# A change to a kernel

A Trainium2 kernel in raw Bass. Each change is traced through the code before it is run; then its result is given, and at the end why.

## The inputs

From the reference program:

~~~python
D_MODEL = 1024
BATCH = 1
SEQ = 256
DEPTH = 2
N_MIXERS = 2
MLA_HEADS = 8
MLA_Q_RANK = 384
MLA_KV_RANK = 256
MLA_NOPE_DIM = 128
MLA_ROPE_DIM = 64
MLA_V_DIM = 128
ROPE_THETA = 10000.0
MOBA_HEADS = 8
MOBA_HEAD_DIM = D_MODEL // MOBA_HEADS
MOBA_BLOCK = 256
MOBA_TOP_K = 3
REL_BUCKETS = 32
REL_MAX_DISTANCE = 1024
D_FF = 4 * D_MODEL
Q_BLOCK = 128
RMS_EPS = 1e-6
N_MLA_LAYERS = (DEPTH + 1) // 2
N_MOBA_LAYERS = DEPTH // 2
DEPTH_2 = 1
GRID_W = 64
CTX_LEN = 256
EPS = 1e-6
NA_HEADS = 8
HEAD_DIM = 64
NA_WIDTH = NA_HEADS * HEAD_DIM
NA_ROWS = 8
NA_COLS = 16
SSD_HEADS = 8
SSD_HEAD_DIM = 64
SSD_WIDTH = SSD_HEADS * SSD_HEAD_DIM
SSD_GROUPS = 2
SSD_STATE = 128
SSD_CONV = 3
SSD_CHUNK = 128
GN = SSD_GROUPS * SSD_STATE
XBC_WIDTH = SSD_WIDTH + 2 * GN
MIX_WIDTH = NA_WIDTH + SSD_WIDTH
IN_WIDTH = 3 * NA_WIDTH + SSD_WIDTH + XBC_WIDTH + 2 * SSD_HEADS
D_FF_2 = 2816
FFN_CONV = 3
_drawn_inputs = setup_inputs
def setup_inputs(seed=0):
    out = dict(first_inputs(seed))
    for name, value in second_inputs(seed + 1).items():
        if name != "x":
            out[name + "_2"] = value
    return out
def setup_inputs(seed=0):
    import zlib
    import numpy as np
    out = dict(_drawn_inputs(seed))
    spreads = {}
    factors = {'mla_q_a_norm': 5.154,
     'mla_kv_a_norm': 3.461,
     'mla_q_nope_norm': 5.835,
     'mla_q_rope_norm': 8.0,
     'mla_k_nope_norm': 7.248,
     'mla_k_rope_norm': 8.0,
     'moba_q_norm': 8.0,
     'moba_k_norm': 8.0,
     'ctx_2': 5.284,
     'ada_b_2': 4.563,
     'norm1_w_2': 3.671,
     'rpb_2': 8.0,
     'ssd_conv_b_2': 57.518,
     'a_log_2': 3.469,
     'ssd_d_2': 64.0,
     'ssd_norm_w_2': 5.502,
     'norm2_w_2': 3.37,
     'ffn_conv_b_2': 35.345}
    for name, (base, spread) in spreads.items():
        noise = np.random.default_rng([zlib.crc32(name.encode()), seed]).standard_normal(out[name].shape)
        drawn = base * np.exp(spread * noise) if base else spread * noise
        out[name] = __import__('jax').numpy.asarray(drawn.astype(out[name].dtype))
    for name, factor in factors.items():
        out[name] = (out[name] * factor).astype(out[name].dtype)
    return out
~~~

## The kernel

This version passes the check below. Parts that the changes do not touch are left out, as marked.

~~~python
import math
from contextlib import ExitStack
import numpy as np
import concourse.bass as bass
from concourse import mybir
F32 = mybir.dt.float32
F32R = mybir.dt.float32r
I32 = mybir.dt.int32
ALU = mybir.AluOpType
ACT = mybir.ActivationFunctionType
AX = mybir.AxisListType
P = 128
T = 256
D = 1024
# ... lines 15 to 30 left out
CONSTS = dict(ident=128, upto=256, since=256, after=128, before=128, ones=128, causal=384, grid=128, inv_freq=32)
# ... lines 32 to 34 left out
    at, out = 0, {}
# ... lines 36 to 40 left out
CA, RA, KA = starts(COLS), starts(ROWS), starts(CONSTS)
# ... lines 42 to 51 left out
SMALL = [("t5a", 6), ("h0", 4), ("t5b", 18), ("cT", 3), ("kpe", 1), ("qn", 4), ("qp", 2), ("kn", 4), ("att0", 24), ("m0", 4), ("d0", 4),
         ("h1", 4), ("q1", 4), ("k1", 4), ("att1", 24), ("m1", 4), ("d1", 4), ("hx", 4), ("dtrow", 1),
         ("cum", 1), ("cumcol", 1), ("later", 1), ("xsrow", 5), ("state", 2), ("cb", 2),
         ("nq", 2), ("nk", 2), ("na", 46), ("m2", 4), ("d2", 4)]
# ... lines 56 to 58 left out
    small, at = {}, 0
# ... lines 60 to 96 left out
GC, GU, RELEASED, SU = plan()
# ... lines 98 to 115 left out
    extra.update({2 * H - 2 + n: ("T", n) for n in range(2)})
    seq = [("S", 0), ("S", 1), ("G", 0)]
    for i in range(2 * H):
        seq.append(("P", i))
        if i in extra:
            seq.append(extra[i])
        if i + 2 < 2 * H:
            seq.append(("S", i + 2))
        if 2 <= i < H + 2:
            seq.append(("Y", i - 2))
        if i % 2 == 0 and i:
            seq.append(("O", i // 2 - 1))
    seq.append(("O", H - 1))
    units, n = {}, 0
    for kind, i in seq:
        if kind not in ("O", "Y"):
            units[(kind, i)] = n
            n += 1
    return seq, units
def spread(ap, at, n):
# ... lines 136 to 142 stand in the diff
            return stack.enter_context(nc.sbuf_tensor(name, shape, dt))
        def sem(name):
            return stack.enter_context(nc.semaphore(name))
        raw = sbuf("raw", [P, 2, SLOT])
        split = sbuf("split", [P, 2, 2, SLOT], F32R)
        acts = sbuf("acts", [P, 2, 2, 2048], F32R)
        x = sbuf("x", [P, 2, D])
        work = sbuf("work", [P, 6144])
        bias = sbuf("bias", [P, 4096])
        gates = sbuf("gates", [P, 2, D])
        arena = sbuf("arena", [P, 14336])
        cols = sbuf("cols", [P, CA[None]])
        rows = sbuf("rows", [P, RA[None]])
        consts = sbuf("consts", [P, KA[None]])
        stat = sbuf("stat", [P, 384])
        half = sbuf("half", [P, 48])
        posc = sbuf("posc", [P, 2], I32)
        post = sbuf("post", [P, 448], I32)
        t5c = sbuf("t5c", [P, 66])
        t5w = sbuf("t5w", [P, 2, 32], F32R)
# ... lines 163 to 167 left out
        def col(name, a=0, n=None):
            n = COLS[name] - a if n is None else n
            return cols[:, CA[name] + a:CA[name] + a + n]
        def row(name, a=0, n=None):
            n = ROWS[name] - a if n is None else n
            return rows[:, RA[name] + a:RA[name] + a + n]
        def const(name, a=0, n=None):
            n = CONSTS[name] - a if n is None else n
            return consts[:, KA[name] + a:KA[name] + a + n]
        def view(buf, at, *shape):
            n = int(np.prod(shape))
            flat = buf[:, at:at + n]
            if len(shape) == 1:
                return flat
            names = "abcd"[:len(shape)]
            return flat.rearrange(f"p ({' '.join(names)}) -> p {' '.join(names)}", **dict(zip(names, shape)))
        att = work[:, 0:4096]
        xn = view(work, 4096, 2, D)
        part = view(arena, 4096, 16, 512)
        ident = const("ident")
        q0 = view(arena, 0, 2, H * 192)
        kv = view(arena, 3072, 2, H * 256)
        qnT = view(arena, 7168, H, T)
        knT = view(arena, 9216, H, T)
        qpT = view(arena, 11264, 4, T)
        kpT = view(arena, 12288, T)
        kpe2 = view(arena, 12544, 2, 128)
        proj = view(arena, 7168, 2, 704)
        posb, t5d = bias[:, 3072:3520], bias[:, 3776:3808]
        qkv = view(arena, 0, 2, 3 * D)
        q1T = view(arena, 6144, H, T)
        k1T = view(arena, 8192, H, T)
        relu_t = view(arena, 0, 2, 512)
        square_t = view(arena, 1024, 2, 512)
        ctx = view(work, 0, 2, D)
        nqk = view(arena, 0, 2, 2 * NA)
# ... lines 204 to 210 stand in the diff
        xsr = view(arena, 9728, 2, NA)
# ... lines 212 to 222 stand in the diff
        h0T = view(work, 5120, 2, NA)
        gact = view(arena, 1024, 2, T)
        prod_t = view(arena, 2048, 2, T)
        final = arena[:, 8192:8192 + D]
        raw_down = view(arena, 4096, 2, D)
        split_down = acts[:, 1, :, 1024:2048]
        def t5_ind(b):
            return acts[:, 1, :, :].rearrange("p a b -> p (a b)")[:, 0:T5N]
        def t5_rows(b):
            at = 8576 if b % 2 else 0
            return arena[0:32, at:at + T5N]
        CTX0 = 1
        def ctx_term(n, kk):
            at = (12288 if n % 2 else 2048) + 512 * kk
            return arena[:, at:at + 512]
        def act_pair(which, k, a, n):
            return tuple(acts[:, which, p, k * T + a:k * T + a + n] for p in range(2))
# ... lines 240 to 246 stand in the diff
        gemm_ready, down_used = sem("gemm_ready"), sem("chunk_used")
        out_hi, hidden_hi, glu_taps = sem("head_out_hi_ready"), sem("hidden_hi_ready"), sem("glu_outer_taps")
        down_loaded = [sem(f"glu_down_loaded{i}") for i in range(2)]
        down_hi, down_lo, glu_used = sem("glu_down_hi"), sem("glu_down_lo"), sem("glu_down_used")
        act_hi, act_lo = sem("activation_hi_ready"), sem("activation_lo_ready")
        final_in, gates_in = sem("final_loaded"), sem("gates_loaded")
        t5_pos_sb, t5_inds, t5_evicted = sem("t5_params_loaded"), sem("t5_indicators"), sem("t5_evicted")
        t5_stored = [sem(f"t5_rows_stored{i}") for i in range(2)]
        t5_bias_in = sem("t5_bias_loaded")
        gemm_free = [sem(f"gemm_free{i}") for i in range(4)]
        small_ready = sem("small_ready")
        small_free = [sem(f"small_free{i}") for i in range(4)]
        dve_step, pool_step = sem("dve_step"), sem("pool_step")
        normed = sem("rows_normed")
        x_normed = [sem(f"x_normed{t}") for t in range(2)]
        x_added, x_sq = sem("gated_product_added"), sem("x_squares_summed")
        latents_normed, heads_normed = sem("latents_normed"), sem("heads_normed")
        sq_ready, sq_used = sem("squares_ready"), sem("squares_used")
        angles, rotations = sem("angles_ready"), sem("rotations_ready")
        max_ready, exp_done, probs_ready = sem("max_ready"), sem("exp_done"), sem("probs_ready")
# ... lines 267 to 279 left out
        def sbank(u):
            return ps[4 + u % 4]
# ... lines 282 to 285 left out
        def small_out(eng, u):
            eng.wait_ge(small_ready, u + 1)
        def small_gone(eng, u):
            eng.wait_ge(small_free[u % 4], u // 4 + 1)
# ... lines 290 to 312 left out
        def chunk_width(c):
            for name, n, _, _ in GEMMS:
                j = c - GC[name]
                if 0 <= j < n:
                    return weights[name].shape[2]
# ... lines 318 to 331 left out
        def _(sp):
            sp.dma_start(x[:, :, :], x_in).then_inc(x_in_sb, 16)
            def load(name, j, i=None, pitch=0):
                c = GC[name] + j
                w, at = weights[name], j
# ... lines 337 to 340 left out
            def load_all(name):
                for j in range(weights[name].shape[0]):
# ... lines 343 to 347 left out
            def load_mlp(name, turns, first=0):
# ... lines 349 to 351 left out
                for j in range(3 + 8 * turns, weights[name].shape[0]):
# ... lines 353 to 355 left out
            sp.dma_start(gates[:, :, :].rearrange("p a b -> p (a b)"), gates_dram).then_inc(gates_in, 16)
# ... lines 357 to 362 left out
            sp.dma_start(ctx, ctx_in).then_inc(ctx_in_sb, 16)
            load_mlp("mlp1", 3, 3)
            sp.wait_ge(ada_used, 24)
            sp.dma_start(bias[:, :], rpb_in).then_inc(rpb_loaded, 16)
# ... lines 367 to 376 left out
            def load_down(step, i=None):
                if i is not None or step >= 2:
                    sp.wait_ge(down_lo, step - 1 if i is None else 4 * i + (step - 1))
                w = weights["glu_down"]
# ... lines 381 to 402 left out
        def _(pool):
# ... lines 404 to 410 left out
            def ada_load(j, land):
                u = j % 2
                pool.dma_start(land[:, 2048 * u:2048 * u + 2048], weights["ada"][j]).then_inc(ada_in[u], 16)
# ... lines 414 to 418 left out
            for n in range(8):
                pool.wait_ge(ctx_terms, n + 1)
                pool.wait_ge(ada_used, n + 1)
                ada_load(n + 2, att)
                acc, t = part[:, 12 + n // 2, :], [ctx_term(n, kk) for kk in range(4)]
                sums = [(t[0], t[0], t[1]), (t[2], t[2], t[3])] + ([(t[0], t[0], t[2]), (acc, acc, t[0])] if n % 2
                                                                   else [(acc, t[0], t[2])])
                for m, (dst, a, b) in enumerate(sums):
                    if m > 1:
                        pool.wait_ge(pool_step, CTX0 + 7 * (n // 2) + 3 * (n % 2) + m)
                    pool.tensor_tensor(dst, a, b, ALU.add).then_inc(pool_step, 1)
            for j in (10, 11):
                pool.wait_ge(ada_used, j - 1)
                ada_load(j, att)
            roots(6, 8)
            pool.wait_ge(small_ready, SU["att1"] + 24)
            for j in (12, 13):
                ada_load(j, bias)
            roots(8, 10)
            for j in range(14, 24):
# ... lines 439 to 446 stand in the diff
            def small_start(u):
                if u >= 4:
                    pe.wait_ge(small_free[u % 4], u // 4)
            def gemm_start(u, i=None):
                if u >= 4:
                    pe.wait_ge(gemm_free[u % 4], u // 4 if i is None else i + u // 4)
            def weights_in(c, i=None, pitch=0):
                pe.wait_ge(lo_ready, c + 1 if i is None else pitch * i + (c + 1))
            def slot(c, kts, width):
                return tuple(split[:, c % 2, p, 0:kts * width].rearrange("p (k n) -> p k n", k=kts) for p in range(2))
            def product(out_, a, b, first, last):
                pe.matmul(out_, a[0], b[0], start=first, stop=False)
                pe.matmul(out_, a[0], b[1], start=False, stop=False)
                return pe.matmul(out_, a[1], b[0], start=False, stop=last)
            def flip(u, pieces, large=False):
                (gemm_start if large else small_start)(u)
                for at, src in pieces:
                    k, m = src.shape[0], src.shape[1]
                    ins = pe.transpose((gbank if large else sbank)(u)[0:m, at:at + k], src, ident[0:k, 0:k])
                ins.then_inc(gemm_ready if large else small_ready, 1)
# ... lines 467 to 683 left out
            def modulation_and_context(n):
                modulation(1, n)
                if n == 27:
                    pe.wait_ge(normed, 4)
                    for m in range(4):
                        flip(GU["hc"] + m, [(T * a + P * t, ctx[:, t, (2 * m + a) * P:(2 * m + a + 1) * P])
# ... lines 690 to 724 left out
            for j in range(2):
# ... lines 726 to 728 left out
                if j == 0:
                    gemm_gone(pe, GU["dt"])
                    small_start(SU["dtrow"])
                    for n in range(4):
                        ins = pe.transpose(sbank(SU["dtrow"])[:, 16 * n:16 * n + 16], cum[:, P * n:P * n + P],
                                           ident[0:16, 0:16])
# ... lines 735 to 742 left out
            def cumulative():
                pe.wait_ge(dA_ready, 1)
                u = SU["cum"]
# ... lines 746 to 751 left out
            def cumulative_columns():
                small_gone(pe, SU["cum"])
                u = SU["cumcol"]
                small_start(u)
                for n in range(4):
                    ins = pe.transpose(sbank(u)[:, 16 * n:16 * n + 16], cum[:, P * n:P * n + P], ident[0:16, 0:16])
# ... lines 758 to 778 left out
            def state_products():
                for g in range(2):
                    u = SU["cb"] + g
# ... lines 782 to 786 left out
            def window_cols():
                pe.wait_ge(nqk_ready, 1)
                for n in range(2):
                    flip(SU["nq"] + n, [(T * a + P * t, nqk[:, t, (2 * n + a) * P:(2 * n + a + 1) * P])
                                        for a in range(2) for t in range(2)])
                for n in range(2):
                    flip(SU["nk"] + n, [(T * a + P * t, nqk[:, t, NA + (2 * n + a) * P:NA + (2 * n + a + 1) * P])
# ... lines 794 to 799 left out
            for t in range(2):
                flip(SU["xsrow"] + 2 + t, [(P * f, xsT[:, f, T + t * P:T + (t + 1) * P]) for f in range(4)])
            for j in range(2):
                c, u = GC["k"] + j, GU["k"] + 3 * j
                rows_units(c, u, KD, 256, 256, both[:2])
                if j == 0:
                    flip(SU["xsrow"] + 4, [(P * (2 * t + g), BT[:, g, T + t * P:T + (t + 1) * P])
                                           for t in range(2) for g in range(2)])
                cols_unit(c, u + 2, (0, 1), (1, 1))
                if j == 0:
                    context_states()
                    state_products()
            rows_units(GC["z"], GU["z"], 4, 512, 512, both[:2], 2, between=window_cols)
            for u in range(SU["nq"], SU["nq"] + 4):
                small_gone(pe, u)
            for u in (GU["k"] + 2, GU["k"] + 5):
                gemm_gone(pe, u)
            for u in range(GU["v"], GU["v"] + 4):
                gemm_gone(pe, u)
            for u in range(2):
# ... lines 820 to 833 stand in the diff
                    pr = att[:, 1024 + 512 * (i % 2):1536 + 512 * (i % 2)]
                    flip(window_unit(kind, i), [(P * k, pr[:, P * k:P * k + P]) for k in range(4)])
                elif kind == "O":
                    u = pair_unit(i // 2)
                    a = 64 * (i % 2)
                    for t in range(2):
                        small_gone(pe, window_unit("P", 2 * i + t))
                    if i % 2 == 0:
                        gemm_start(u)
                    pt = view(att, 2048 + 1024 * (i % 2), 4, T)
                    for k in range(4):
                        val = (nv if k < 2 else ncv)[:, k % 2, i * 64:(i + 1) * 64]
                        ins = pe.matmul(gbank(u)[a:a + 64, 0:T], val, pt[:, k, :], start=k == 0, stop=k == 3)
# ... lines 847 to 859 stand in the diff
                        for u in (yu, yu + 1):
                            gemm_start(u)
                    pe.wait_ge(w_mat, i + 1)
                    wm = Wm[:, i % 2, :]
                    for t, parts in enumerate(([(0, 0), (384, 0), (512, 1)], [(128, 0), (256, 1), (640, 1)])):
                        for m, (at, tile) in enumerate(parts):
                            ins = pe.matmul(gbank(yu + t)[:, i * 64:(i + 1) * 64], wm[:, at:at + P],
                                            xsr[:, tile, i * 64:(i + 1) * 64], start=m == 0, stop=m == 2)
                        if i == H - 1:
                            ins.then_inc(gemm_ready, 1)
                    if i < H - 1:
                        ins.then_inc(y_used, 1)
                elif kind == "F":
                    t, d = i // 2, i % 2
                    u = window_unit(kind, i)
                    small_start(u)
                    for g in range(2):
                        ins = pe.matmul(sbank(u)[:, g * 256:(g + 1) * 256], CT[:, g, t * P:(t + 1) * P],
                                        h0T[:, d, g * 256:(g + 1) * 256], start=True, stop=True)
                    ins.then_inc(small_ready, 1)
# ... lines 880 to 921 left out
        def _(act):
            act.dma_start(post[:, :], t5_pos_in).then_inc(t5_pos_sb, 16)
            act.dma_start(t5c[:, :], t5_cols_in).then_inc(t5_pos_sb, 16)
            act.dma_start(consts[:, :], consts_in).then_inc(consts_in_sb, 16)
            for dst, src in ((cols[:, :], cols_in), (rows[:, :], rows_in),
                             (posc[:, :], pos_col_in)):
                act.dma_start(dst, src).then_inc(params_in, 16)
            def copy(out_, in_, scale=None):
                if scale is None:
                    return act.activation(out_, in_, ACT.Copy)
                return act.activation(out_, in_, ACT.Copy, scale=scale)
            def split_hi(c, i=None, pitch=0):
# ... lines 934 to 936 left out
                copy(split[:, c % 2, 0, 0:n], raw[:, c % 2, 0:n]).then_inc(hi_ready, 1)
# ... lines 938 to 942 left out
            def empty(u, dst, n=512, scale=None, a=0):
                gemm_out(act, u)
                src = gbank(u)[:, a:a + n]
                copy(dst, src, scale).then_inc(gemm_free[u % 4], 1)
            def small_empty(u, dst, n=512, scale=None):
                small_out(act, u)
                copy(dst, sbank(u)[:, 0:n], scale).then_inc(small_free[u % 4], 1)
            def pair(buf, n):
                return buf[:, 2 * n:2 * n + 2, 0:T]
            def halves(u, n=2, m=T):
                return sbank(u)[:, 0:n * m].rearrange("p (a b) -> p a b", a=n)
            def pair_empty(u, dst, scale=None):
                small_out(act, u)
                copy(dst, halves(u), scale).then_inc(small_free[u % 4], 1)
            def cols_hi(name, which=0, ns=range(4)):
                for n in ns:
# ... lines 959 to 963 left out
                    copy(tokens_of(which, 0, k, t), quarters_of(n)).then_inc(act_hi, 1)
            def two_hi(name, n, which=0):
                (gemm_gone if which else small_gone)(act, (GU if which else SU)[name] + n)
                copy(two_of(which, 0, n), value_of(name, n)).then_inc(act_hi, 1)
# ... lines 968 to 979 left out
            def norm_second_tile(root):
                act.wait_ge(roots_ready, root)
                copy(xn[:, 1, :], x[:, 1, :], stat[:, 1:2]).then_inc(x_normed[1], 1)
# ... lines 983 to 1011 left out
            def t5_evict(b):
                for n in range(6):
                    u = SU["t5b"] + 6 * (b - 1) + n if b else SU["t5a"] + n
                    small_out(act, u)
                    if b >= 2 and n == 0:
                        act.wait_ge(t5_stored[b % 2], 16 * (b // 2))
                    act.activation(t5_rows(b)[:, 512 * n:512 * (n + 1)], sbank(u)[0:32, :], ACT.Identity,
                                   bias=t5c[0:32, 65:66]).then_inc(small_free[u % 4], 1)
# ... lines 1020 to 1045 left out
            for n, fs in enumerate((2, 2, 1)):
                small_out(act, SU["cT"] + n)
                for f in range(fs):
                    k = 2 * n + f
                    ins = copy(acts[:, 1, 0, k * T:(k + 1) * T], sbank(SU["cT"] + n)[:, f * T:(f + 1) * T],
# ... lines 1051 to 1055 left out
            for name, dst, each, per in (("mla_uq", q0, 192, 2), ("mla_ukv", kv, 256, 4)):
                for m in range(8):
# ... lines 1058 to 1067 left out
                    copy(dst[:, t, 2 * each * p:2 * each * (p + 1)], gbank(u)[:, 0:2 * each])\
# ... lines 1069 to 1072 left out
            for n in range(4):
                pair_empty(SU["qn"] + n, pair(qnT, n), col("q_nope"))
            for n in range(2):
                pair_empty(SU["qp"] + n, pair(qpT, n))
            for n in range(4):
                pair_empty(SU["kn"] + n, pair(knT, n), col("k_nope"))
            used(GC["mla_ukv"] + 1)
            def causal_attention(name, count):
# ... lines 1081 to 1092 left out
                def head_out(h):
                    u = SU[name] + unit_c[("O", h)]
                    small_out(act, u)
                    copy(acts[:, 1, 0, h * T:(h + 1) * T], sbank(u)[:, 0:T]).then_inc(out_hi, 1)
# ... lines 1097 to 1111 left out
            def square_relu(name, beside=None, peel=0):
                def hidden(s, i=None):
# ... lines 1114 to 1122 left out
                    copy(hi, square_t[:, s % 2, :]).then_inc(hidden_hi, 1)
                mlp(name, 16, 3, hidden, beside, peel)
            project_and_cols("mla_o", "m0")
            def ctx_products(n, i=None):
# ... lines 1127 to 1132 left out
                for kk in range(4):
                    k = 4 * (j % 2) + kk
                    ins = copy(ctx_term(j, kk), att[:, 2048 * (j % 2) + 512 * kk:2048 * (j % 2) + 512 * (kk + 1)],
# ... lines 1136 to 1145 left out
            with act.Fori(0, 2) as i:
                for j in range(4):
                    used(c0 + j, i, 4)
                    for m in range(j - 1, j + 1) if j % 2 else ():
# ... lines 1150 to 1154 left out
                        copy(qkv[:, m % 2, bass.ds(i * 1024 + 512 * (m // 2), 512)], gbank(u)[:, :],
# ... lines 1156 to 1162 left out
            for n in range(4):
                pair_empty(SU["q1"] + n, pair(q1T, n), col("moba_q"))
            for n in range(4):
                pair_empty(SU["k1"] + n, pair(k1T, n), col("moba_k"))
# ... lines 1167 to 1206 left out
                    act.activation(y, y, ACT.Silu).then_inc(conv_act, 1)
            used(GC["q"])
            small_gone(act, SU["cumcol"])
            act.activation(stat[:, 320:384], stat[:, 256:320], ACT.Exp).then_inc(ecum_ready, 1)
            u = SU["later"]
            small_out(act, u)
            act.activation(tmp(7), sbank(u)[:, 0:64], ACT.Exp).then_inc(small_free[u % 4], 1)
            used(GC["q"] + 1)
            for n, dst in enumerate((xsr[:, 0], xsr[:, 1], cxsr[:, 0], cxsr[:, 1])):
                small_empty(SU["xsrow"] + n, dst)
            for j in range(2):
                if j == 0:
                    small_empty(SU["xsrow"] + 4, Bcr[:, :, :, :].rearrange("p a b c -> p (a b c)"))
                used(GC["k"] + j)
                u = GU["k"] + 3 * j + 2
                gemm_out(act, u)
                copy(nkT[:, 2 * j:2 * j + 2, T:2 * T], gbank(u)[:, :].rearrange("p (a b) -> p a b", a=2))\
                    .then_inc(gemm_free[u % 4], 1)
                if j == 0:
                    for d in range(2):
# ... lines 1227 to 1233 stand in the diff
            for t in range(2):
                u = GU["z"] + t
                gemm_out(act, u)
                act.activation(sz[:, t, :], gbank(u)[:, :], ACT.Silu).then_inc(gemm_free[u % 4], 1)
            def pair_out(p):
                u = pair_unit(p)
                gemm_out(act, u)
                copy(acts[:, 1, 0, p * T:(p + 1) * T], gbank(u)[:, 0:T]).then_inc(out_hi, 1)
            for i in range(2 * H + 1):
                if i < 2 * H:
                    u = window_unit("S", i)
                    act.wait_ge(max_ready, 2 * H + i + 1)
                    act.activation(att[:, 1024 + 512 * (i % 2):1536 + 512 * (i % 2)], sbank(u)[:, :], ACT.Exp,
                                   bias=stat[:, 56 + i % 2:57 + i % 2], accum_out=stat[:, 60 + i % 2:61 + i % 2])\
                        .then_inc(small_free[u % 4], 1)
                if 2 <= i < H + 2:
                    h = i - 2
                    small_gone(act, window_unit("G", h))
                    act.activation(E[h % 2], E[h % 2], ACT.Exp).then_inc(seg_exp, 1)
                if i:
                    h, t = (i - 1) // 2, (i - 1) % 2
                    u = window_unit("P", i - 1)
                    small_out(act, u)
                    copy(view(att, 2048 + 1024 * (h % 2), 4, T)[:, :, t * P:(t + 1) * P], halves(u, 4, P))\
                        .then_inc(small_free[u % 4], 1)
                if i >= 6 and i % 4 == 2:
                    pair_out(i // 4 - 1)
            for n in range(2):
                u = window_unit("T", n)
                small_out(act, u)
                for a in range(2):
                    k = 4 + 2 * n + a
                    ins = copy(acts[:, 1, 0, k * T:(k + 1) * T], sbank(u)[:, T * a:T * (a + 1)],
# ... lines 1267 to 1273 left out
            def glu(s, i=None):
                u, b, k = GU["glu"] + s, s % 2, 0 if i is None else i
                w = cols[:, bass.ds(12 * k + (CA["fconv_w"] + 3 * s + 1), 1)]
                bb = cols[:, bass.ds(4 * k + (CA["fconv_b"] + s), 1)]
# ... lines 1278 to 1284 left out
                copy(acts[:, 1, 0, 512 * b:512 * b + T], prod_t[:, b, :]).then_inc(hidden_hi, 1)
# ... lines 1286 to 1288 left out
                copy(split_down[:, 0, :], raw_down[:, b, :]).then_inc(down_hi, 1)
# ... lines 1290 to 1297 left out
        def _(v):
# ... lines 1299 to 1350 left out
            def cols_scale(name, n, gain, shift=None, large=False):
                u, (k, _) = (GU if large else SU)[name] + n, place(name, n)
                free = (gemm_free if large else small_free)[u % 4]
                dst = quarters_of(n)
                (gemm_out if large else small_out)(v, u)
# ... lines 1356 to 1380 left out
            def two_values(name, n, gain, shift, which=0):
                u = (GU if which else SU)[name] + n
                (gemm_out if which else small_out)(v, u)
# ... lines 1384 to 1389 left out
                ins.then_inc((gemm_free if which else small_free)[u % 4], 1)
# ... lines 1391 to 1396 left out
            def scaled_lo(name, n, k0, tiles, gain, hi):
# ... lines 1398 to 1406 left out
                ins.then_inc(small_free[u % 4], 1)
            def add_scaled(u, n):
                half, t = n // 2, n % 2
                dst = x[:, t, 512 * half:512 * (half + 1)]
                small_out(v, u)
                v.scalar_tensor_tensor(dst, sbank(u)[:, :], stat[:, 4 + t:5 + t], dst, ALU.mult, ALU.add)\
                    .then_inc(small_free[u % 4], 1)
            def add_units(units, ns, small=False, gate=None):
                free, bank = (small_free, sbank) if small else (gemm_free, gbank)
                for n in ns:
                    u, half, t = units + n, n // 2, n % 2
                    dst = x[:, t, 512 * half:512 * (half + 1)]
                    (small_out if small else gemm_out)(v, u)
# ... lines 1420 to 1628 left out
            def causal_attention(name, scale, bias_of, count):
                def logits(h):
                    b = h % 2
                    u = SU[name] + unit_c[("S", h)]
                    small_out(v, u)
                    lg = att[:, 512 * b:512 * b + 384]
                    v.scalar_tensor_tensor(lg, sbank(u)[:, 0:384], scale, bias_of(h), ALU.mult, ALU.add)\
                        .then_inc(small_free[u % 4], 1)
# ... lines 1637 to 1649 left out
                def head_lo(h):
                    u = SU[name] + unit_c[("O", h)]
                    v.wait_ge(out_hi, count + h + 1)
                    v.tensor_tensor(acts[:, 1, 1, h * T:(h + 1) * T], sbank(u)[:, 0:T],
                                    acts[:, 1, 0, h * T:(h + 1) * T].bitcast(F32), ALU.subtract)\
                        .then_inc(small_free[u % 4], 1)
# ... lines 1656 to 1678 left out
            def ada_half(layer, n, i=None):
# ... lines 1680 to 1688 left out
                dst = arena[:, bass.ds(1024 * k + (4096 + 512 * chunk), 512)]
# ... lines 1690 to 1744 left out
            with v.Fori(0, 2) as i:
                for j in range(4):
                    used(GC["qkv"] + j, i, 4)
                    for m in range(j - 1, j + 1) if j % 2 else ():
                        v.wait_ge(sq_ready, 4 * i + (17 + m))
                        sq = att[:, 512 * (m % 2):512 * (m % 2) + 512].rearrange("p (a b) -> p a b", a=4)
                        v.tensor_reduce(stat[:, bass.ds(8 * i + (8 + 16 * (m % 2) + 4 * (m // 2)), 4)], sq, AX.X,
# ... lines 1752 to 1772 left out
            norm_rows(ctx, ctx, xn)
# ... lines 1774 to 1777 left out
                        two_values("hc", m, adac[:, 64:72], adac[:, 32:40], 1)
                if n == 30:
                    for m in range(2):
                        two_lo("hc", HC_ORDER[m], HI0["hc"] + m + 1, 1)
            mlp("mlp1", 16, 3, 12, square_relu("mlp1"), lambda n, i=None: ada_half(1, n, i), after=modulation_and_context)
            for n in range(4):
                add_scaled(SU["d1"] + n, n)
            for n in range(4):
                small_gone(v, SU["d1"] + n)
            norm_x(4)
            for m in (2, 3):
                two_lo("hc", HC_ORDER[m], HI0["hc"] + m + 1, 1)
            for layer in range(2):
                for g in range(2):
                    gemm_gone(v, GU[f"ada{layer}"] + 1 + g)
            used(GC["mlp1"] + 31)
            modulated_lo("hx", adac[:, 48:56], adac[:, 0:8])
            v.wait_ge(act_lo, LO["hx"])
            all_used("v", 2)
            z_, az, ez, uz, lz, se, mk = (tmp(k) for k in range(7))
            dt = stat[:, 96:160]
# ... lines 1799 to 1804 stand in the diff
            def outer_taps(n):
                u, y, m = conv_units[n]
                if n % 2 == 0:
                    used(GC["xs"] + n // 2)
                v.wait_ge(conv_mid, n + 1)
                y = y.rearrange("p (a b) -> p a b", a=m)
                src = gbank(u)[:, 0:m * T].rearrange("p (a b) -> p a b", a=m)
                step(v.scalar_tensor_tensor(y[:, :, 1:T], src[:, :, 0:T - 1], col("conv_w", 3 * n, 1), y[:, :, 1:T],
                                            ALU.mult, ALU.add))
                settle()
                v.scalar_tensor_tensor(y[:, :, 0:T - 1], src[:, :, 1:T], col("conv_w", 3 * n + 2, 1), y[:, :, 0:T - 1],
                                       ALU.mult, ALU.add).then_inc(gemm_free[u % 4], 1)
            outer_taps(0)
            outer_taps(1)
            u = SU["dtrow"]
            small_out(v, u)
            v.tensor_tensor(z_.rearrange("p (a b) -> p a b", a=4), sbank(u)[:, 0:64].rearrange("p (a b) -> p a b", a=4),
                            spread(row("dt_bias"), 0, 4), ALU.add).then_inc(small_free[u % 4], 1)
            small_gone(v, u)
            v.scalar_tensor_tensor(az, z_, -1.0, z_, ALU.mult, ALU.max).then_inc(sp_abs, 1)
# ... lines 1825 to 1868 left out
            u = SU["cum"]
            small_out(v, u)
            v.tensor_copy(cum, sbank(u)[0:16, :]).then_inc(small_free[u % 4], 1)
            used(GC["q"])
            u = SU["cumcol"]
            small_out(v, u)
            v.tensor_copy(stat[:, 256:320], sbank(u)[:, 0:64]).then_inc(small_free[u % 4], 1)
# ... lines 1876 to 1896 left out
            for g in range(2):
                u = SU["cb"] + g
                small_out(v, u)
# ... lines 1900 to 1906 left out
                v.tensor_tensor(cbm[:, g, 640:768], b[:, 384:512], since, ALU.mult).then_inc(small_free[u % 4], 1)
# ... lines 1908 to 1912 left out
            def window_logits(i):
                h, t, b = i // 2, i % 2, i % 2
                u = window_unit("S", i)
                small_out(v, u)
# ... lines 1917 to 1935 left out
            def decay(h):
                u = window_unit("G", h)
                small_out(v, u)
                if h == 0:
                    for g in range(2):
                        small_gone(v, SU["cb"] + g)
# ... lines 1942 to 1944 left out
                for n, (a, e, src, t) in enumerate(parts):
                    c = 256 + 16 * t + h if n < 2 else 256 + 32 + 16 * t + 8 + h
                    ins = v.tensor_scalar(E[h % 2][:, a:e], sbank(u)[:, src:src + e - a], stat[:, c:c + 1], 0.0,
                                          ALU.subtract, ALU.min)
                    if n == 3:
                        ins.then_inc(small_free[u % 4], 1)
# ... lines 1951 to 1953 left out
            def matrix(h):
# ... lines 1955 to 1957 left out
                for n, (a, e, src, t) in enumerate(parts):
                    c = 96 + 16 * t + h if n < 2 else 96 + 16 * t + 8 + h
                    ins = v.scalar_tensor_tensor(Wm[:, h % 2, a:e], E[h % 2][:, a:e], stat[:, c:c + 1],
# ... lines 1961 to 1971 left out
            def carried_rows(n):
# ... lines 1973 to 1975 left out
                small_out(v, u)
                c = 320 + 32 * d + 16 * t + 8 * d
                v.tensor_tensor(heads(tm), heads(sbank(u)[:, :]), spread(stat[:, c:c + 8], 1, 64), ALU.mult)\
                    .then_inc(small_free[u % 4], 1)
# ... lines 1980 to 2025 left out
            for n in range(2):
# ... lines 2027 to 2035 left out
                ins.then_inc(small_free[u % 4], 1)
# ... lines 2037 to 2042 left out
            def glu(s, i=None):
                u, b, k = GU["glu"] + s, s % 2, 0 if i is None else i
                v.wait_ge(glu_mid, 4 * k + (s + 1))
                for tap in (0, 2):
                    w = cols[:, bass.ds(12 * k + (CA["fconv_w"] + 3 * s + tap), 1)]
# ... lines 2048 to 2081 left out
def t5_thresholds():
    n = np.arange(1, 4096)
    exact = BUCKETS // 2
    large = exact + (np.log(n.astype(np.float32) / np.float32(exact)) / np.float32(math.log(1024 / exact))
                     * np.float32(BUCKETS - exact)).astype(np.int32)
    bucket = np.where(n < exact, n, np.minimum(large, BUCKETS - 1))
    return np.array([0] + [n[bucket >= b][0] for b in range(1, BUCKETS)], np.float32)
def constants():
    i = np.arange(P)
    upto = (i[:, None] <= i[None, :]).astype(np.float32)
    one = np.ones((P, P), np.float32)
    c = np.zeros((P, KA[None]), np.float32)
    def put(name, a):
        c[:, KA[name]:KA[name] + CONSTS[name]] = a
    mask = np.where(i[None, :] <= i[:, None], 0.0, NEG)
    put("ident", np.eye(P))
    put("upto", np.concatenate([upto, one], 1))
    put("since", np.concatenate([one, upto.T], 1))
    put("after", (i[:, None] > i[None, :]))
    put("before", (i[:, None] < i[None, :]))
    put("ones", one)
    put("causal", np.concatenate([np.zeros((P, P)), mask, mask], 1))
    tok = np.arange(T)
    freqs = np.float32(10000.0) ** (-np.arange(16, dtype=np.float32) / np.float32(16))
    ang = np.concatenate([(tok // 64).astype(np.float32)[:, None] * freqs, (tok % 64).astype(np.float32)[:, None] * freqs], 1)
# ... lines 2107 to 2115 stand in the diff
    g = {k: np.asarray(a) for k, a in inputs.items()}
    def chunks(w, kts, width):
        k, n = w.shape
        w = w.reshape(k // (P * kts), kts, P, n // width, width)
        return np.ascontiguousarray(w.transpose(3, 0, 2, 1, 4).reshape(-1, P, kts * width))
    w2 = g["w_in_2"][0]
    up, nf = g["ffn_w_up_2"][0], FF2 // P
    glu_up = np.concatenate([chunks(up[:, :FF2], KD, P).reshape(nf, P, KD, P),
                             chunks(up[:, FF2:], KD, P).reshape(nf, P, KD, P)], 3).reshape(nf, P, SLOT)
    def mlp(layer):
        parts = (chunks(g["mlp_w_in"][layer], KD, 256), chunks(g["mlp_w_out"][layer], 2, D))
        return np.stack([parts[down][step] for down, step in alternate(FF // 256)])
    ada = g["ada_w_2"][0].reshape(2, 4, P, 12, 512).transpose(3, 0, 2, 1, 4).reshape(24, P, 2048)
    weights = {
        "mla_in": chunks(g["mla_w_in"][0], 4, 352), "mla_uq": chunks(g["mla_w_uq"][0], 3, 384),
        "mla_ukv": chunks(g["mla_w_ukv"][0], 2, 1024), "mla_o": chunks(g["mla_w_o"][0], 4, 512),
        "mlp0": mlp(0), "qkv": chunks(g["moba_w_qkv"][0], 4, 512), "moba_o": chunks(g["moba_w_o"][0], 4, 512),
        "mlp1": mlp(1), "ada": np.ascontiguousarray(ada), "dt": chunks(w2[:, 3072:], 8, 16),
        "xs": chunks(w2[:, 2048:2560], 8, 256), "bc": chunks(w2[:, 2560:3072], 8, 256),
        "q": chunks(w2[:, 0:512], 4, 512), "k": chunks(w2[:, 512:1024], 8, 256),
# ... lines 2136 to 2138 left out
    def tiles(a):
        return a.reshape(-1, P).T
    ada_b = g["ada_b_2"][0].reshape(6, D)
    col = {
# ... lines 2143 to 2146 left out
        "norm1": tiles(g["norm1_w_2"]), "norm2": tiles(g["norm2_w_2"]),
        "ada_cols": tiles(ada_b[[0, 1, 3, 4]]),
        "conv_w": g["ssd_conv_w_2"][0].reshape(3, 8, P).transpose(2, 1, 0).reshape(P, 24),
        "conv_b": tiles(g["ssd_conv_b_2"]),
        "fconv_w": g["ffn_conv_w_2"][0].reshape(3, KF2, P).transpose(2, 1, 0).reshape(P, 3 * KF2),
        "fconv_b": tiles(g["ffn_conv_b_2"]), "ssd_norm": tiles(g["ssd_norm_w_2"]),
        "c": tiles(g["c_2"]), "c_ctx": tiles(g["c_ctx_2"]),
    }
    row = {
        "q_rope": g["mla_q_rope_norm"], "k_rope": g["mla_k_rope_norm"],
        "dt_bias": g["dt_bias_2"], "a_log": g["a_log_2"], "ssd_d": g["ssd_d_2"],
    }
    rpb = g["rpb_2"][0]
    wide = np.full((H, 15, 64 + 127), NEG, np.float32)
    wide[:, :, 48:79] = rpb
    col_start = np.clip(np.arange(64) - 8, 0, 48)
    per_w = np.full((64, H, 15, 64), NEG, np.float32)
    for w in range(64):
        a = col_start[w]
        per_w[w, :, :, a:a + 16] = wide[:, :, 63 - w + a:63 - w + a + 16]
# ... lines 2167 to 2173 stand in the diff
    t5_pos[:, :, :384] = np.concatenate([pos, pos[:P]])
    t5_pos[:, BUCKETS - 1, :384] = -np.concatenate([np.arange(T), np.arange(P)])
    t5_cols[:, :, 64] = np.append(t5_thresholds()[1:], 1.0)
    for q in range(4):
        t5_cols[q, :BUCKETS - 1, 8 * q:8 * q + 8] = table[1:]
        t5_cols[q, :BUCKETS - 1, 32 + 8 * q:40 + 8 * q] = table[:-1]
        t5_cols[q, BUCKETS - 1, 8 * q:8 * q + 8] = NEG
        for m in range(2):
            at = P * m + 32 * q
            t5_pos[q, :, 384 + 32 * m:416 + 32 * m] = pos[at:at + 32]
            t5_pos[q, BUCKETS - 1, 384 + 32 * m:416 + 32 * m] = -np.arange(at, at + 32)
    t5_cols[0, :, 65] = np.tile(table[0], 4)
    rows_tiled = lambda a: np.ascontiguousarray(a.reshape(2, P, D).transpose(1, 0, 2))
    data = {
# ... lines 2188 to 2194 stand in the diff
        "gates": np.ascontiguousarray(ada_b[[2, 5]].reshape(1, 2 * D)), "final": g["final_norm_w_2"].reshape(1, D),
    }
    nc = bacc.Bacc("TRN2", target_bir_lowering=False, num_devices=1)
    arrays = {}
    def dram(name, a):
        arrays[name] = a
        return nc.dram_tensor(name, a.shape, mybir.dt.from_np(a.dtype), kind="ExternalInput").ap()
    w_aps = {k: dram("w_" + k, a) for k, a in weights.items()}
    d = {k: dram("in_" + k, a) for k, a in data.items()}
    for k in ("rows", "gates", "final"):
# ... lines 2205 to 2211 stand in the diff
~~~

## The check

Each version is built for the chip and then run in the instruction-level simulator with its race detector on. The run must end, and the outputs must be finite and agree with the reference within bounds. A version can fail by a data race, a semaphore race, a deadlock, NaN or inf, wrong values, a read of memory that it has not written, or a refusal by the build. The simulator fills memory that was never written with NaN and refuses most reads of bytes that still belong to an earlier tile.

## Change 1, to the kernel above

~~~diff
--- before.py
+++ after.py
@@ -136,7 +136,9 @@
     dims = [list(x) for x in ap.ap]
     dims.insert(1 + at, [0, n])
     return bass.AP(ap.tensor, ap.offset, dims)
-def program(nc, weights, x_in, ctx_in, cols_in, rows_in, consts_in, select_in, pos_col_in, t5_pos_in, t5_cols_in, rpb_in, gates_dram,
+def repeated(ap, at, n):
+    return bass.AP(ap.tensor, ap.offset + at, [list(ap.ap[0]), [0, n]])
+def program(nc, weights, x_in, ctx_in, cols_in, rows_in, consts_in, pos_col_in, t5_pos_in, t5_cols_in, rpb_in, gates_dram,
             final_dram, t5_dram, out):
     with ExitStack() as stack:
         def sbuf(name, shape, dt=F32):
@@ -204,7 +206,7 @@
         nv = view(arena, 2048, 2, NA)
         ncv = view(arena, 3072, 2, NA)
         sz = view(arena, 4096, 2, NA)
-        nqT = view(arena, 5120, 4, T)
+        nqT = view(arena, 5120, 4, T), view(arena, 8192, 4, T)
         nkT = view(arena, 6144, 4, 2 * T)
         BT = view(arena, 8192, 2, 2 * T)
         CT = view(arena, 9216, 2, T)
@@ -212,11 +214,10 @@
         cxsr = view(arena, 10752, 2, NA)
         Bcr = view(arena, 11776, 2, 2, P)
         cbm = view(arena, 12288, 2, 768)
-        cum = arena[0:16, 13824:14336]
+        cum, cum_rows = arena[0:16, 13824:14336], arena[:, 13824:14336]
         tmp = lambda k: arena[:, 12288 + 64 * k:12352 + 64 * k]
-        E = (work[:, 0:768], arena[:, 8192:8960])
+        E = (work[:, 0:768], arena[:, 0:768])
         Wm = view(arena, 10752, 2, 768)
-        select = arena[0:16, 0:2048]
         xsT = view(work, 4096, 4, 2 * T)
         xw = view(work, 2048, 2, 2, NA)
         yrow = view(work, 4096, 2, NA)
@@ -240,7 +241,7 @@
         x_in_sb = sem("x_loaded")
         ctx_in_sb = sem("ctx_loaded")
         params_in, consts_in_sb = sem("params_loaded"), sem("consts_loaded")
-        select_in_sb = sem("select_loaded")
+        zeros_ready = sem("zero_rows_ready")
         rpb_loaded = sem("rpb_loaded")
         w_loaded = [sem(f"w_loaded{i}") for i in range(2)]
         hi_ready, lo_ready = sem("w_hi_ready"), sem("w_lo_ready")
@@ -439,8 +440,13 @@
                 pool.wait_ge(ada_used, j - 1)
                 ada_load(j, bias)
             roots(10, 11)
-            small_out(pool, SU["nk"] + 1)
-            pool.dma_start(select, select_in).then_inc(select_in_sb, 16)
+            pool.memset(cum_rows, 0.0).then_inc(zeros_ready, 1)
+            pool.wait_ge(zeros_ready, 1)
+            pool.memset(nqT[0][64:128], 0.0).then_inc(zeros_ready, 1)
+            pool.wait_ge(zeros_ready, 2)
+            small_out(pool, SU["cb"] + 1)
+            pool.memset(nqT[1][0:64], 0.0).then_inc(zeros_ready, 1)
+            pool.wait_ge(zeros_ready, 3)
             roots(11, len(ROOTS))
         @block.tensor
         def _(pe):
@@ -820,14 +826,14 @@
                 small_gone(pe, SU["xsrow"] + u)
             for d in range(2):
                 small_gone(pe, SU["state"] + d)
+            pe.wait_ge(zeros_ready, 3)
             yu = GU["y"]
             for kind, i in seq_w:
                 if kind == "S":
                     u = window_unit(kind, i)
                     h, t = i // 2, i % 2
-                    a = 64 * (h % 2)
                     small_start(u)
-                    pe.matmul(sbank(u)[:, :], nqT[a:a + 64, h // 2, t * P:(t + 1) * P], nkT[a:a + 64, h // 2, :],
+                    pe.matmul(sbank(u)[:, :], nqT[h % 2][:, h // 2, t * P:(t + 1) * P], nkT[:, h // 2, :],
                               start=True, stop=True).then_inc(small_ready, 1)
                 elif kind == "P":
                     pe.wait_ge(probs_ready, 2 * H + i + 1)
@@ -847,13 +853,11 @@
                     if i % 2:
                         ins.then_inc(gemm_ready, 1)
                 elif kind == "G":
-                    if i == 0:
-                        pe.wait_ge(select_in_sb, 16)
                     u = window_unit(kind, i)
                     small_start(u)
                     for d in range(2):
-                        ins = pe.matmul(sbank(u)[:, d * T:(d + 1) * T], select[:, (8 * d + i) * P:(8 * d + i + 1) * P],
-                                        cum[:, d * T:(d + 1) * T], start=True, stop=True)
+                        ins = pe.matmul(sbank(u)[:, d * T:(d + 1) * T], repeated(ident, 8 * d + i, P),
+                                        cum_rows[:, d * T:(d + 1) * T], start=True, stop=True)
                     ins.then_inc(small_ready, 1)
                 elif kind == "Y":
                     if i == 0:
@@ -1227,7 +1231,10 @@
                         small_empty(SU["state"] + d, h0T[:, d, :])
             used(GC["z"])
             for n in range(2):
-                pair_empty(SU["nq"] + n, pair(nqT, n), 0.125)
+                u = SU["nq"] + n
+                small_out(act, u)
+                copy(pair(nqT[0], n)[0:64], halves(u)[0:64], 0.125)
+                copy(pair(nqT[1], n)[64:128], halves(u)[64:128], 0.125).then_inc(small_free[u % 4], 1)
             for n in range(2):
                 pair_empty(SU["nk"] + n, pair(nkT, n))
             used(GC["z"] + 1)
@@ -1799,6 +1806,7 @@
             used(GC["dt"])
             u = GU["dt"]
             gemm_out(v, u)
+            v.wait_ge(zeros_ready, 1)
             v.tensor_copy(cum, gbank(u)[0:16, :]).then_inc(gemm_free[u % 4], 1)
             conv_units = [(GU["xs"] + f, xsT[:, f, :], 2) for f in range(4)] \
                 + [(GU["bc"] + g, BT[:, g, :], 2) for g in range(2)] + [(GU["bc"] + 2 + g, CT[:, g, :], 1) for g in range(2)]
@@ -2107,9 +2115,7 @@
     grid = np.stack([np.cos(ang), np.sin(ang)], 1)
     put("grid", grid.reshape(2, P, 64).transpose(1, 0, 2).reshape(P, 128))
     put("inv_freq", np.float32(10000.0) ** (-np.arange(0, 64, 2, dtype=np.float32) / np.float32(64)))
-    select = np.zeros((16, 16, P), np.float32)
-    select[np.arange(16), np.arange(16)] = 1.0
-    return c, select.reshape(16, 16 * P)
+    return c
 def kernel(**inputs):
     import concourse.bacc as bacc
     from concourse.bass_utils import run_bass_kernel_spmd as run
@@ -2167,7 +2173,7 @@
     rpb_l = np.empty((2, 64, 2, H, 4, 64), np.float32)
     for r in range(4):
         rpb_l[r % 2, :, r // 2] = per_w[:, :, 7 - r:11 - r, :]
-    consts, select = constants()
+    consts = constants()
     table, pos = g["rel_bias_table"], g["positions"].reshape(T)
     t5_cols = np.zeros((4, BUCKETS, 66), np.float32)
     t5_pos = np.empty((4, BUCKETS, 448), np.int32)
@@ -2188,7 +2194,7 @@
         "x": rows_tiled(g["x"][0]), "ctx": rows_tiled(g["ctx_2"][0]),
         "cols": np.ascontiguousarray(np.concatenate([col[k] for k in COLS], 1)),
         "rows": np.concatenate([row[k].reshape(-1) for k in ROWS])[None],
-        "consts": consts, "select": select,
+        "consts": consts,
         "pos_col": np.ascontiguousarray(g["positions"].reshape(2, P).T), "t5_pos": t5_pos.reshape(P, 448),
         "t5_cols": t5_cols.reshape(P, 66),
         "rpb": np.ascontiguousarray(rpb_l.reshape(P, 4096)),
@@ -2205,7 +2211,7 @@
         d[k] = bass.AP(d[k].tensor, 0, [[0, P], [1, data[k].shape[1]]])
     out = nc.dram_tensor("out", (P, 2, D), F32, kind="ExternalOutput").ap()
     t5_dram = nc.dram_tensor("t5_rows", (32, 4 * T5N), F32, kind="Internal").ap()
-    program(nc, w_aps, d["x"], d["ctx"], d["cols"], d["rows"], d["consts"], d["select"], d["pos_col"],
+    program(nc, w_aps, d["x"], d["ctx"], d["cols"], d["rows"], d["consts"], d["pos_col"],
             d["t5_pos"], d["t5_cols"], d["rpb"], d["gates"], d["final"], t5_dram, out)
     got = run(nc, [arrays], core_ids=[0]).results[0]["out"]
     return np.ascontiguousarray(got.reshape(P, 2, D).transpose(1, 0, 2).reshape(1, T, D))
~~~

### Trace

1. The diff in order.
 - `repeated` is new: an AP with the partition dim of its source and a free dim of step 0. `select_in` leaves the signature.
 - `nqT` becomes two views, arena 5120:6144 and 8192:9216. The second covers exactly the columns of `BT`.
 - `cum_rows` is all 128 partitions of arena 13824:14336. `E[1]` moves from 8192:8960 to 0:768. `select` (partitions 0-15, 0:2048) goes.
 - `select_in_sb` becomes `zeros_ready`.
 - Pool: three memsets replace the select DMA; the wait on `SU["nk"] + 1` becomes one on `SU["cb"] + 1`.
 - PE: a wait for `zeros_ready` 3; S matmuls over 128 rows; G matmuls with `repeated(ident, ...)`.
 - ACT: nq eviction in two half copies.
 - DVE: `v.wait_ge(zeros_ready, 1)` before the first `cum` write.
 - Host: `select` is dropped.

2. Host side. `constants()` returns `c` alone, and the caller is `consts = constants()`. The signature reads `consts_in, pos_col_in`; the call passes `d["consts"], d["pos_col"]`. The positions agree, and no printed use of `select` remains.

3. G arithmetic. For i=0, d=0 the stationary operand is column 0 of `ident` repeated 128 times, so lhsT[k, m] is 1 only at k=0. The output is `cum_rows[0, n]` on every row. For i=3, d=1 the column is 11; for i=7, d=1 it is 15. The old `select` gave row 8d+i as well, from `select[np.arange(16), np.arange(16)] = 1.0`. The AP is [[row, 128], [0, 128]] at `ap.offset + at`, the form `spread` already builds; the partition dim steps one row, as the Trainium skill's SBUF page demands, and a later step of 0 stays in the partition. Outputs are columns 0:256 and 256:512 of one bank, 512 fp32 in all, each with `start=True`; they are disjoint and nothing accumulates later. Correct.

4. Do rows 16-127 of `cum_rows` hold anything but zero when G reads? The pool memsets all 128 partitions, then DVE writes rows 0-15 after `zeros_ready` 1, so the memset cannot wipe the data. Neighbouring views: `cbm` ends at 12288+1536 = 13824, `Wm` at 12288, and `tmp(7)` at 12800. None reaches 13824. Later `cum` writes touch `[0:16]` only. Stale NaN times zero is therefore excluded.

5. Could the first memset strike an earlier tenant of 13824:14336? `ctx_term(n, 3)` for odd n starts at 12288+1536 = 13824. Its reader is the pool: for n=7, the sum with m=1 reads t[3]; m=2 then waits `CTX0 + 21 + 3 + 2` = 27, which includes that sum. ACT wrote the term before `ctx_terms` 8. The tenant is finished.

6. The second memset, arena 5120:6144 partitions 64-127, has no gate of its own against earlier users of that range beyond `roots(10, 11)`. Is something still using `part[:, 2]` and `part[:, 3]`, which are 5120:6144? DVE's `ada_half` writes there, and PE's modulation reads there during mlp0. Which norm root 10 serves is in omitted lines. The printed calls place `roots(8, 10)` after att1 and root 11 onwards after the old nk wait, while DVE norms m1 rows and `ctx` before mlp1 and calls `norm_x(4)` after it. Root 10 therefore fits `norm_x(4)`. DVE reaches that after `small_gone(v, SU["d1"] + n)`, hence after mlp1's products. PE matmuls complete in program order, per the skill's TensorE page, so the modulation reads before d1 are finished too. After that, `sz` is 4096:5120, `nkT` starts at 6144 and `nv`/`ncv` end at 4096; none touches the range until nq. The suspicion closes on the printed order, with the root number inferred.

7. The third memset overlays `BT` on partitions 0-63. Readers of `BT`: the flip into `xsrow+4`, then `state_products`, which makes units `cb` and `cb+1`. `small_out(pool, SU["cb"] + 1)` waits `small_ready` >= `SU["cb"] + 2`, the increment of the last of them; the flip precedes it on PE. The F matmuls read `CT` at 9216:9728, outside. ACT writes partitions 64-127 of the same columns after `small_out(act, u)` for nq, and `window_cols` runs during z, after `state_products`. Both halves follow the last read. The two writers hold disjoint partitions.

8. S arithmetic. Head 0: `nqT[0][:, 0]` has rows 0-63 from ACT and zero rows 64-127, against `nkT[:, 0]`; only the first half counts. Head 1: `nqT[1][:, 0]` has zero rows 0-63 and data in 64-127. Heads 6 and 7 use index 3. The opposite half of `nkT` is finite: columns 0:256 from nk and 256:512 from the k units. Values agree with the old 64-row products.

9. ACT's first half copy carries no increment; the second carries `small_free`. ACT is strict FIFO in the skill's queue description, and both are copies of equal size on one engine. The same last-of-several increment follows the two-copy loop over `cT`. PE's loop `for u in range(SU["nq"], SU["nq"] + 4): small_gone(pe, u)` waits for it before S. Partition starts 0 and 64 match between PSUM source and SBUF destination.

10. `E[1]` at 0:768 lies on `nqk` (0:2048). Its readers are the nq and nk flips. `decay(1)` waits `small_out(v, u)` for G 1, later on PE than those flips, so they have finished. `relu_t` is past; `gact` starts at 1024. `carried_rows` uses a `tm` whose place is omitted. The `final` columns, 8192:9216, now hold `nqT[1]`, whose last read is S 15. The old `E[1]` was read in the same columns until `matrix(7)`, later than that, so an old sufficient gate covers it.

11. Semaphore and cycle check. Only the pool increments `zeros_ready`, and it waits after each one, so 1, 2, 3 arrive in order. Pool waits for `cb+1`; PE makes that before its wait for 3. DVE's wait for 1 needs only root 10, which DVE requested earlier. Roots 11 onwards formerly waited for nk, later than cb, so nothing becomes later. No cycle. GpSimd memsets touch SBUF only.

12. Weighing: the riskiest new access is the early memset of `nqT[0][64:128]`, closed by `roots(10, 11)` following the drain of d1. The `BT` overlay is closed by the `cb+1` wait, and the zero rows of `cum_rows` by `zeros_ready`. No fault follows from the printed lines; the forecast is a pass, with some doubt left for omitted users of arena 0:768 and for the root numbering.

Verdict before the run: it passes the check (chance of passing: 82 in 100).

### Result

The version passed the check. It also gave the right result on a Trainium2 chip.

## Why change 1 passed

A near version failed with a data race:

~~~text
RaceCondition: Serialization hazard (Pool instruction with Q7 core 4 writing SBUF partitions 64-79 then Pool instruction with Q7 core 0 writing SBUF partitions 64-79): the earlier instruction is Pool instruction #70 and engine Pool is only synchronized with Pool instructions through #58 when the current instruction issues; two Q7 cores both reading, or both writing, the same 16 SBUF partitions at the same time can corrupt data and hang the Pool engine (seen on trn2 hardware). Make the Pool engine wait for the earlier instruction's completion before it issues the current one.
Earlier instruction:
[cut]
~~~

From that version to this one:

~~~diff
--- before.py
+++ after.py
@@ -442,7 +442,10 @@
             roots(10, 11)
             pool.memset(cum_rows, 0.0).then_inc(zeros_ready, 1)
+            pool.wait_ge(zeros_ready, 1)
             pool.memset(nqT[0][64:128], 0.0).then_inc(zeros_ready, 1)
+            pool.wait_ge(zeros_ready, 2)
             small_out(pool, SU["cb"] + 1)
             pool.memset(nqT[1][0:64], 0.0).then_inc(zeros_ready, 1)
+            pool.wait_ge(zeros_ready, 3)
             roots(11, len(ROOTS))
         @block.tensor
~~~

The easiest break is between consecutive Pool memsets. `pool.memset(cum_rows, 0.0)` starts at partition 0, so Q7 core 4 writes partitions 64-79. `pool.memset(nqT[0][64:128], 0.0)` starts at partition 64, so core 0 writes those same partitions. The columns differ (13824:14336 against 5120:6144), so no byte overlaps; the hazard is two cores on one group of 16 partitions.

The line that keeps it right is `pool.wait_ge(zeros_ready, 1)`. It holds back the second memset until the first has completed. The near version lacked it, and its message names exactly core 4 on 64-79, then core 0 on 64-79. The earlier instruction is thus likely the `cum_rows` memset; the message numbers it #70 but does not name its line.

The deciding rule, including the possible corruption and hang, comes from the message. The settled core count from the start partition explains the pair. The Trainium skill's GPSIMD page supports the need for a wait: consecutive Pool instructions are no barrier between Q7 cores.

`pool.wait_ge(zeros_ready, 2)` likewise completes the start-64 memset before later Pool work. What the third wait alone prevents was not run. The passing version also gave the right result on the chip.

The trace in hindsight. One clause of step 10 is false: it puts `matrix(7)` later than S 15. In the printed sequence `("Y", 7)` is appended at i = 9 and needs the `Wm` of `matrix(7)`, while `("S", 15)` is appended only at i = 13, so `matrix(7)` is the earlier of the two. An old gate on `matrix(7)` would therefore not cover the last read of `nqT[1]`; the gate of the `final` load is in left-out lines, and only the pass speaks for it. The trace's other byte and column checks support the pass, but the core hazard was missed. Step 11 notes that the pool "waits after each one" only to order the semaphore values 1, 2, 3. It does not see that the start changes from partition 0 to 64, which moves 64-79 from core 4 to core 0. Step 12 therefore names the early `nqT[0]` memset as riskiest for its old tenant, closed by `roots(10, 11)`, rather than for its neighbour on the Pool.

Step 6 rested on an inferred root number, step 10 on an omitted `tm`, and step 9's comparison on an increment in left-out lines. The pass shows no fault there in this version; it does not confirm the root number.

To carry over. When a change puts Pool memsets with different start partitions one after another, map each Q7 core from each operand's start and check for a completion wait wherever two cores meet the same 16 partitions, even if the columns are disjoint.
